# A change to a kernel

A Trainium2 kernel in raw Bass. Each change is traced through the code before it is run; then its result is given, and at the end why.

## The inputs

From the reference program:

~~~python
D_MODEL = 1024
BATCH = 1
SEQ = 256
DEPTH = 2
HEAD_DIM = 64
D_MIX = D_MODEL
A_WIDTH = D_MIX // 4
A_GROUPS = A_WIDTH // HEAD_DIM
CHUNK = 128
B_WIDTH = D_MIX // 2
B_HEADS = B_WIDTH // HEAD_DIM
DILATED_PATTERNS = ((128, 1), (512, 4), (2048, 16))
C_WIDTH = D_MIX - A_WIDTH - B_WIDTH
C_HEADS = C_WIDTH // HEAD_DIM
RET_CHUNK = 128
ROPE_BASE = 10000.0
IN_COLS = 2 * A_WIDTH + 3 * B_WIDTH + 4 * C_WIDTH
N_GROUPS = 4
EXPERTS_PER_GROUP = 4
N_EXPERTS = N_GROUPS * EXPERTS_PER_GROUP
TOP_K_INNER = 2
EXPERT_HIDDEN = D_MODEL // 2
EPS = 1e-6
kernel_name = 'hybrid_gmlp_dilated_retention_hmoe'
_drawn_inputs = setup_inputs
def setup_inputs(seed: int = 0) -> dict:
    key = jax.random.key(seed)
    ks = jax.random.split(key, 20)
    L, D = DEPTH, D_MODEL
    def nrm(k, shape, scale):
        return scale * jax.random.normal(k, shape, jnp.float32)
    return {
        'x': nrm(ks[0], (BATCH, SEQ, D), 1.0),
        'norm1': 1.0 + nrm(ks[1], (L, D), 0.05),
        'w_in': nrm(ks[2], (L, D, IN_COLS), D ** -0.5),
        'a_ln_g': 1.0 + nrm(ks[3], (L, A_WIDTH), 0.05),
        'a_ln_b': nrm(ks[4], (L, A_WIDTH), 0.02),
        'a_ws': nrm(ks[5], (L, A_GROUPS, CHUNK, CHUNK), CHUNK ** -0.5),
        'a_bs': 1.0 + nrm(ks[6], (L, A_GROUPS, CHUNK), 0.1),
        'ret_gn': 1.0 + nrm(ks[7], (L, C_WIDTH), 0.05),
        'w_out': nrm(ks[8], (L, D_MIX, D), D_MIX ** -0.5),
        'norm2': 1.0 + nrm(ks[9], (L, D), 0.05),
        'router_g': nrm(ks[10], (L, D, N_GROUPS), D ** -0.5),
        'router_gb': nrm(ks[11], (L, N_GROUPS), 0.01),
        'router_e': nrm(ks[12], (L, D, N_EXPERTS), D ** -0.5),
        'router_eb': nrm(ks[13], (L, N_EXPERTS), 0.01),
        'w_gate': nrm(ks[14], (L, N_EXPERTS, D, EXPERT_HIDDEN), D ** -0.5),
        'w_up': nrm(ks[15], (L, N_EXPERTS, D, EXPERT_HIDDEN), D ** -0.5),
        'w_down': nrm(ks[16], (L, N_EXPERTS, EXPERT_HIDDEN, D), EXPERT_HIDDEN ** -0.5),
        'final_norm': 1.0 + nrm(ks[17], (D,), 0.05),
    }
def setup_inputs(seed=0):
    import zlib
    import numpy as np
    out = dict(_drawn_inputs(seed))
    spreads = {}
    factors = {'a_ln_b': 4.402, 'router_gb': 2.902}
    for name, (base, spread) in spreads.items():
        noise = np.random.default_rng([zlib.crc32(name.encode()), seed]).standard_normal(out[name].shape)
        drawn = base * np.exp(spread * noise) if base else spread * noise
        out[name] = jnp.asarray(drawn.astype(out[name].dtype))
    for name, factor in factors.items():
        out[name] = (out[name] * factor).astype(out[name].dtype)
    return out
~~~

## The kernel

This version passes the check below. Parts that the changes do not touch are left out, as marked.

~~~python
import numpy as np
import concourse.bass as bass
from concourse import mybir
from contextlib import ExitStack
F32 = mybir.dt.float32
F32R = mybir.dt.float32r
I32 = mybir.dt.int32
U32 = mybir.dt.uint32
ALU = mybir.AluOpType
ACT = mybir.ActivationFunctionType
AX = mybir.AxisListType
P = 128
D = 1024
SEQ = 256
DEPTH = 2
T = SEQ // P
DC = D // P
HD = 64
COLS = 512
HID = D // 2
HC = HID // P
A_W, B_W, C_W = D // 4, D // 2, D // 4
GROUPS, PER_GROUP = 4, 4
EXPERTS = GROUPS * PER_GROUP
PAIRS = EXPERTS // 2
SLOTS = P // 2
GROUP = 4
GROUP_SLOTS = GROUP * P
HALF_SLOTS = GROUP_SLOTS // 2
GATHER_IN = {0: (0, 1), GROUP - 1: (1, 0), GROUP + 1: (1, 1)}
# ... lines 31 to 37 stand in the diff
GELU_CUBE = 0.044715
CONST_PARTS = [("ident", P), ("ones", P), ("logc", 3 * P), ("decay", 4 * 2 * P), ("cos", SEQ), ("sin", SEQ),
               ("before", P), ("slot", SLOTS), ("index", EXPERTS), ("causal", P)]
CONST_AT, _n = {}, 0
for _name, _w in CONST_PARTS:
    CONST_AT[_name] = (_n, _n + _w)
    _n += _w
CONST_COLS = _n
CONST_FIRST = 2 * P
def constant_table():
    c = np.zeros((P, CONST_COLS), np.float32)
    def put(name, v):
        a, b = CONST_AT[name]
        c[:, a:b] = v.reshape(P, b - a)
    i = np.arange(P)
    put("ident", np.eye(P))
    def logc(t, s):
        d = t[:, None] - s[None, :]
        n = ((d >= 0) & (d <= 128)) * 1.0 + ((d >= 0) & (d % 4 == 0)) + ((d >= 0) & (d % 16 == 0))
        return np.where(n > 0, np.log(np.maximum(n, 1)), NEG)
    put("logc", np.concatenate([logc(i, i), logc(i + P, np.arange(SEQ))], 1))
    g = 1.0 - 2.0 ** (-5.0 - np.arange(4))
    dist = np.concatenate([i[None, :] - i[:, None], P + i[None, :] - i[:, None]], 1)
    put("decay", np.where(dist[:, None, :] >= 0, g[None, :, None] ** np.maximum(dist, 0)[:, None, :], 0) * HD ** -0.5)
# ... lines 62 to 72 left out
class Signal:
    def __init__(self, sem, turn, start=0):
        self.sem, self.turn, self.start = sem, turn, start
    def at(self, i, k):
        return i * self.turn + (k + self.start)
    def item(self, g0, i, k):
        return g0 * self.turn + (i * self.turn + k + self.start)
    def group(self, g0, q, k):
        return (g0 >> 2) * self.turn + (q * self.turn + k + self.start)
def hybrid_trunk(nc, x_in, norm1, w_in, a_ln_g, a_ln_b, a_ws, a_bs, ret_gn, w_out, norm2, router_g, router_gb,
                 router_e, router_eb, w_gate, w_up, w_down, final_norm, table, out):
    ctx = ExitStack()
    with ctx:
# ... lines 86 to 99 left out
        piece_hi = [over("piece_hi0", [P, DC, COLS], gate_a_at + 4 * 2 * DC * SEQ)]
# ... lines 101 to 104 left out
        lo_homes = [over(f"piece_lo{s}", [P, DC, COLS], at) for s, at in
                    enumerate((up_at, up_at + 4 * DC * COLS, down_at, down_at + 4 * DC * COLS))]
# ... lines 107 to 115 left out
        piece_hi.append(over("piece_hi1", [P, DC, COLS], nc.sbuf_base - 4 * DC * GROUP_SLOTS))
# ... lines 117 to 121 left out
        at = 0
# ... lines 123 to 191 left out
        psum = ctx.enter_context(nc.psum_tensor("psum", [P, 8, 512], F32))
# ... lines 193 to 204 left out
        squared, summed = signal("squared", 1 + 2 * T), signal("summed", 1)
# ... lines 206 to 245 left out
        scattered, x_added = signal("scattered", 4), signal("x_added", 4, 3)
# ... lines 247 to 259 left out
        PIECE_AFTER = {ZA: BQ + 1, CQK: BK + 1, CVG: ZA + 1, BV: CVG + 1}
        PIECE_COL = {BQ: 2 * A_W, BK: 2 * A_W + B_W, CQK: 2 * A_W + 3 * B_W, ZA: 0, BV: 2 * A_W + 2 * B_W,
                     CVG: 2 * A_W + 3 * B_W + 2 * C_W}
        SPLIT = {BK: 0, ZA: 1, CQK: 2, CVG: 3, BV: 4, 6: 5, 7: 6}
        HI_BUFFER = {BK: 1, ZA: 0, CQK: 1, CVG: 0, BV: 1, 6: 0, 7: 1}
        HI_AFTER = {CQK: BK + 1, CVG: ZA + 1, BV: CQK + 1, 6: CVG + 1, 7: BV + 1}
        def gather_out(q, b, c):
            if (q, b) == (0, 0):
                return psum[:, 4 + c // 2, c % 2 * HALF_SLOTS:(c % 2 + 1) * HALF_SLOTS]
            return psum[:, GATHER_BANKS[q, b][c % 4], 0:HALF_SLOTS]
        def gathered_count(b, c):
            return b * DC + c + 1
        def half_slots(b):
            return slice(b * HALF_SLOTS, (b + 1) * HALF_SLOTS)
        def tokens_ready(eng, g0, q, b, c):
            if (q, b) == (0, 0):
                eng.wait_ge(xT_ready.sem, xT_ready.group(g0, q, c + 1))
            elif c % 2 == 0:
                eng.wait_ge(xT_ready.sem, xT_ready.group(g0, q, b * DC + c + 2))
            elif q == 0:
                eng.wait_ge(xT_ready_d.sem, xT_ready_d.group(g0, q, c + 1))
            else:
                eng.wait_ge(xT_ready_d.sem, xT_ready_d.group(g0, q, b * DC // 2 + c // 2 + 1))
        def piece_arrived(eng, l, j):
            eng.wait_ge(piece_loaded[j].sem, piece_loaded[j].at(l, 16))
        OUT_BANK = ((3, 7), (0, 1))
        def added_bank(i, n, t):
            return 4 + 2 * n + t if i == PAIRS - 1 else 6 + t
        MIXED_BANK = (4, 2)
        block = ctx.enter_context(nc.Block())
        @block.sync
        def _(sp):
            x_tiles = x_in.rearrange("b (t p) d -> p (b t) d", p=P)
            for t in range(T):
                sp.dma_start(x[:, t], x_tiles[:, t]).then_inc(x_loaded[t].sem, 16)
            for l in range(DEPTH):
                first = 0 if l == 0 else sp.value_load(items[0:1, 1:2], min_val=0, max_val=4 * PAIRS * DEPTH)
                def load_piece(j, src):
                    if l == 0 and j < 4:
                        pass
                    elif j < 2:
                        sp.wait_ge(upped.sem, upped.at(first, 0))
                    elif j < 4:
                        sp.wait_ge(downed.sem, downed.at(first, 0))
                    else:
                        sp.wait_ge(projected.sem, projected.at(l, j - 3))
                    settle(sp)
                    if j == BQ:
                        for b in range(2):
                            half = slice(None), slice(4 * b, 4 * b + 4), slice(None)
                            sp.dma_start(piece[j][half], src[half]).then_inc(bq_loaded[b].sem, 16)
                        return
                    sp.dma_start(piece[j], src).then_inc(piece_loaded[j].sem, 16)
                def load_halves(dst, src, loaded, used, g, q, back=0, quarter=None):
                    quarters = dst.shape[2] // 4
# ... lines 315 to 330 left out
                for j in range(6):
                    load_piece(j, w_in_p[bass.ds(l, 1), :, :, PIECE_COL[j]:PIECE_COL[j] + COLS]
# ... lines 333 to 335 left out
                for n in range(2):
# ... lines 337 to 342 left out
                    load_piece(6 + n, w_out_p[bass.ds(l, 1), :, :, n * COLS:(n + 1) * COLS]
# ... lines 344 to 347 left out
                load_experts(up_w, up_d, up_loaded, upped, first, l * PAIRS, 1)
                sp.wait_ge(attended.sem, attended.at(l, 2))
                settle(sp)
                load_experts(gate_w[0], gate_d, gate_loaded[0], None, None, l * PAIRS)
                load_experts(gate_w[1], gate_d, gate_loaded[1], None, None, l * PAIRS + 1, experts=(0,))
                for n in range(2):
                    sp.wait_ge(out_done.sem, out_done.at(l, T + n + 1))
                    settle(sp)
                    load_experts(down_w, down_d, down_loaded, None, None, l * PAIRS, experts=(n,))
                    if n == 0:
                        load_experts(gate_w[1], gate_d, gate_loaded[1], None, None, l * PAIRS + 1, experts=(1,))
                sp.wait_ge(items_ready.sem, items_ready.at(l, 1))
                settle(sp)
                last = sp.value_load(items[0:1, 1:2], min_val=PAIRS, max_val=4 * PAIRS * DEPTH)
                def pair(g):
                    return sp.snap((g & (PAIRS - 1)) + l * PAIRS)
# ... lines 364 to 369 left out
                load_gate(first + 2, 0)
                load_up(first + 1)
                load_down(first + 1)
                load_gate(first + 3, 1)
                load_up(first + 2)
                load_down(first + 2)
                load_up(first + 3, quarter=up_last)
                load_down(first + 3, quarter=down_last)
                with sp.Fori(first + 4, last, 4) as g0:
# ... lines 379 to 386 left out
            for n in range(2):
                for t in range(T):
                    sp.wait_ge(out_ready[t].sem, n + 1)
                    sp.dma_start(out_t[:, t, n * COLS:(n + 1) * COLS], h[:, t, n * COLS:(n + 1) * COLS]).then_inc(out_stored[t].sem, 16)
# ... lines 391 to 393 left out
        def _(pool):
# ... lines 395 to 407 left out
            for l in range(DEPTH):
# ... lines 409 to 419 left out
                if l == DEPTH - 1:
# ... lines 421 to 423 left out
            pool.wait_ge(decayed.sem, decayed.at(DEPTH - 1, 1))
            pool.dma_start(C("decay"), final_norm.rearrange("(a n) -> a n", a=1).to_broadcast([P, D])).then_inc(final_loaded.sem, 16)
        @block.scalar
        def _(act):
            act.dma_start(const[:, 0:CONST_FIRST], table[:, 0:CONST_FIRST]).then_inc(ident_loaded.sem, 16)
            def square(t, dst):
                act.activation(dst[:], x[:, t, :], ACT.Square, accum_out=sumsq[:, t:t + 1]).then_inc(squared.sem, 1)
            act.wait_ge(last_zeroed.sem, 1)
            act.activation(tables[:], last_f[:], ACT.Tanh)
            for l in range(DEPTH):
                first = 0 if l == 0 else act.value_load(items[0:1, 1:2], min_val=0, max_val=4 * PAIRS * DEPTH)
# ... lines 435 to 459 left out
                        ins = act.activation(scores[:, j, P:3 * P], scores[:, j, P:3 * P], ACT.Exp,
                                             bias=nmax[:, k, 4 + j:5 + j], scale=-1.0, accum_out=denom[:, k, 4 + j:5 + j])
                    if j == 3:
                        ins.then_inc(exped.sem, 1)
                def copy_probs(k):
                    act.wait_ge(probs_turned.sem, probs_turned.at(l, k + 1))
                    for b in (range(3) if k == 0 else (0, 2)):
                        ins = act.activation(probsT[:, k, b].rearrange("p j t -> p (j t)"), psum[:, 4 + b, :], ACT.Copy)
                    ins.then_inc(probs_copied_a.sem, 1)
                last_half = slice(None), slice(DC // 2, DC)
                act.wait_ge(gain1_loaded.sem, gain1_loaded.at(l, 16))
                for b in range(2):
                    act.wait_ge(turned.sem, turned.at(l, b + 1))
                    for c in range(4 * b, 4 * b + 4):
                        ins = act.activation(hT_first[:, c, 0:P], psum[:, 4 + b, (c % 4) * P:(c % 4 + 1) * P], ACT.Copy, scale=gain1[:, c:c + 1])
                    ins.then_inc(turn_copied_a.sem, 1)
                act.wait_ge(turn_copied_d.sem, turn_copied_d.at(l, 2))
                act.wait_ge(turn_copied_a.sem, turn_copied_a.at(l, 2))
                first_half = slice(None), slice(0, DC // 2)
                act.activation(hT_parts[0][last_half], hT_first[last_half], ACT.Copy).then_inc(hT_hi_ready.sem, 1)
                act.wait_ge(bq_loaded[1].sem, bq_loaded[1].at(l, 16))
                act.activation(piece_hi[0][last_half], piece[BQ][last_half], ACT.Copy).then_inc(bq_hi_ready.sem, 1)
                act.activation(hT_parts[0][first_half], hT_first[first_half], ACT.Copy).then_inc(hT_hi_ready.sem, 1)
                split_hi(BK)
# ... lines 484 to 490 stand in the diff
                split_hi(ZA)
                act.wait_ge(rstd_in_ready.sem, rstd_in_ready.at(l, 1))
                copy_tokens_of(BK, 0)
                split_hi(CQK)
                copy_piece(ZA, za[:, 0, :], rstd_in[:, 0:1])
                act.wait_ge(proj_copied_d.sem, proj_copied_d.at(l, ZA + 1))
                act.wait_ge(proj_copied_a.sem, proj_copied_a.at(l, ZA))
                act.activation(work0[:], za.rearrange("p t n -> p (t n)"), ACT.Square).then_inc(gelu_squared.sem, 1)
                exps(0)
                act.wait_ge(gelu_arg.sem, gelu_arg.at(l, 1))
                act.activation(work1[:], work0[:], ACT.Tanh, scale=GELU_CUBE * float(np.sqrt(2.0 / np.pi))).then_inc(gelu_tanh.sem, 1)
                split_hi(CVG)
                copy_tokens_of(CQK, 1)
                copy_probs(0)
                act.wait_ge(tokens_turned.sem, tokens_turned.at(l, 2))
                act.activation(qkc.rearrange("p c t -> p (c t)"), psum[:, PIECE_BANK[CQK]:PIECE_BANK[CQK] + 2, :].rearrange("p b n -> p (b n)"),
                               ACT.Copy).then_inc(proj_copied_a.sem, 1)
                split_hi(BV)
                def mixed_hi(dst, bank):
                    act.activation(dst, psum[:, bank, :].rearrange("p (c t) -> p c t", c=2), ACT.Copy).then_inc(hT_hi_ready.sem, 1)
                def mixed_hi_tiles(chunks, bank):
                    act.activation(mix[0][:, :, chunks, :], psum[:, bank, :].rearrange("p (c t q) -> p t c q", c=2, t=T),
                                   ACT.Copy).then_inc(hT_hi_ready.sem, 1)
# ... lines 514 to 532 left out
                def round_mixed(t, n):
                    half = slice(n * COLS, (n + 1) * COLS)
                    act.activation(x_hi[:, t, :, n * SLOTS:(n + 1) * SLOTS], x[:, t, half].rearrange("p (q c) -> p c q", c=DC),
                                   ACT.Copy).then_inc(x_hi_ready.sem, 1)
                for t in range(T):
                    for n in range(2):
                        half = slice(n * COLS, (n + 1) * COLS)
                        act.wait_ge(x_mixed.sem, x_mixed.at(l, 2 * t + n + 1))
                        act.activation(work1[:, half], x[:, t, half], ACT.Square, accum_out=half_sums[:, t, n:n + 1]).then_inc(squared.sem, 1)
# ... lines 542 to 548 left out
                last = act.alloc_register(f"act_last{l}")
                def copy_pick(g0, i):
                    act.wait_ge(pick_turned.sem, pick_turned.item(g0, i, 1))
                    act.activation(slot_scales[:, i % 2, :], psum[:, 5, 0:2], ACT.Copy)
                    act.activation(pickT[:, i % 2].rearrange("p t n -> p (t n)"), psum[:, 4, 0:SEQ], ACT.Copy).then_inc(pickT_ready.sem, 1)
                def copy_tokens(g0, q, b, chunks=range(DC)):
                    first = (q, b) == (0, 0)
                    for c in chunks if first else chunks[::2]:
                        act.wait_ge(gathered.sem, gathered.group(g0, q, gathered_count(b, c | 1 if first else c)))
                        act.activation(xT[:, c, half_slots(b)], gather_out(q, b, c), ACT.Copy,
                                       scale=gain2[:, c:c + 1]).then_inc(xT_ready.sem, 1 if first else 2)
                def item(g0, i):
                    act.wait_ge(pickT_ready.sem, pickT_ready.item(g0, i, 1))
                    act.wait_ge(gated.sem, gated.item(g0, i, 2))
                    act.activation(sig, psum[:, 0, :], ACT.Tanh, scale=slot_scales[:, i % 2, 0:1]).then_inc(gate_tanh.sem, 1)
                    if i == 0:
                        copy_tokens(g0, *GATHER_IN[i], range(0, DC // 2))
                    act.wait_ge(he_turned.sem, he_turned.item(g0, i, 1))
                    act.activation(heT.rearrange("p c n -> p (c n)"), psum[:, 0, :], ACT.Copy).then_inc(heT_ready.sem, 1)
                    if i in GATHER_IN:
                        copy_tokens(g0, *GATHER_IN[i], range(DC // 2 if i == 0 else 0, DC))
                    if i < PAIRS - 1:
                        copy_pick(g0, i + 1)
                    for n, summed_up in ((0, y_summed.item(g0, i, 1)), (1, downed.item(g0, i, 2))):
                        act.wait_ge((y_summed, downed)[n].sem, summed_up)
                        act.activation(y_hi[:, n * COLS:(n + 1) * COLS], psum[:, 2 + n, :], ACT.Copy).then_inc(y_hi_ready.sem, 1)
                act.reg_mov(last, 4 * PAIRS * DEPTH)
                with act.Fori(first, last, PAIRS) as g0:
                    copy_tokens(g0, 0, 0)
                    copy_pick(g0, 0)
                    for i in range(PAIRS):
                        item(g0, i)
                        if i == 0:
# ... lines 582 to 591 stand in the diff
            act.wait_ge(last_rstd.sem, 1)
            for n in range(2):
                half = slice(n * COLS, (n + 1) * COLS)
                act.activation(h[:, 0, half], work1[:, half], ACT.Copy, scale=rstd[:, 0:1]).then_inc(out_ready[0].sem, 1)
        @block.tensor
        def _(pe):
            for used in (gated, upped, downed, pick_turned):
                for _ in range(used.start):
                    pe.nop().then_inc(used.sem, 1)
            ident = C("ident")
            pe.wait_ge(ident_loaded.sem, 16)
            pe.wait_ge(range_zeroed.sem, 1)
            for l in range(DEPTH):
                prev = 0 if l == 0 else pe.value_load(items[0:1, 1:2], min_val=0, max_val=4 * PAIRS * DEPTH)
                def turn(src, t, bank):
                    for b in range(2):
                        for c in range(4 * b, 4 * b + 4):
                            ins = pe.transpose(psum[:, bank + b, (c % 4) * P:(c % 4 + 1) * P], src[:, t, c::DC], ident)
                        ins.then_inc(turned.sem, 1)
                def three_products(j, o, t, wait=False, between=None, chunks=range(DC)):
                    w = piece_hi[HI_BUFFER[j]], piece_lo[j]
                    parts = ((0, 0), (1, 0), (0, 1))
                    for c in chunks:
                        if between is not None and c == DC // 2:
# ... lines 616 to 699 left out
                                cols = slice((2 * j + k) * HD, (2 * j + k + 1) * HD)
                                o = psum[k * HD:(k + 1) * HD, 4 + j // 2, (j % 2) * SEQ:(j % 2 + 1) * SEQ]
                                if tile == 0:
                                    pe.matmul(o.rearrange("p (b t) -> p b t", b=2), vb[:, 0, cols], probsT[:, b, 0:2, 2 * k + j % 2, :],
                                              start=True, stop=False)
                                else:
                                    ins = pe.matmul(o[:, P:SEQ], vb[:, 1, cols], probsT[:, b, 2, 2 * k + j % 2, :], start=False, stop=True)
                    ins.then_inc(attended.sem, 1)
                def turn_mix(first, bank):
                    for c in range(2):
                        for t in range(T):
                            k = 2 * c + t
                            ins = pe.transpose(psum[:, bank, k * P:(k + 1) * P], h[:, t, (first + c) * P:(first + c + 1) * P], ident)
                    ins.then_inc(turned.sem, 1)
                def retain():
                    pe.wait_ge(decayed.sem, decayed.at(l, 1))
                    for j in range(4):
                        v = slice(j * HD, (j + 1) * HD)
                        pe.matmul(psum[:, 2, j * HD:(j + 1) * HD], decay_first[:, j, 0:P], vgc[:, 0, v], start=True, stop=True)
                        o = psum[:, 2, (4 + j) * HD:(5 + j) * HD]
                        pe.matmul(o, decay_first[:, j, P:SEQ], vgc[:, 0, v], start=True, stop=False)
                        ins = pe.matmul(o, decay_last[:, j, :], vgc[:, 1, v], start=False, stop=True)
                    ins.then_inc(retained.sem, 1)
                for t in range(T):
# ... lines 724 to 730 stand in the diff
                for g in range(4):
                    ins = pe.transpose(psum[:, 7, g * P:(g + 1) * P], ws[:, g, :], ident)
                ins.then_inc(ws_turned.sem, 1)
                project(BK)
                pe.wait_ge(ws_masked.sem, ws_masked.at(l, 1))
                project(ZA, lambda: turn_tokens(0, 6))
                score(0)
                project(CQK)
                turn_probs(0)
                turn_tokens(1, PIECE_BANK[CQK])
                def spatial():
                    pe.wait_ge(vn_ready.sem, vn_ready.at(l, 1))
                    for g in range(4):
                        ins = pe.matmul(psum[:, 7, :].rearrange("p (t n) -> p t n", t=T)[:, :, g * HD:(g + 1) * HD], wsT[:, g, :],
                                        za[:, :, A_W + g * HD:A_W + (g + 1) * HD], start=True, stop=True)
                    ins.then_inc(spatial_done.sem, 1)
                project(CVG, spatial, lambda: score(1))
                pe.wait_ge(rotated.sem, rotated.at(l, 1))
                pe.wait_ge(masked.sem, masked.at(l, 16))
                for c in range(2):
                    for tile in range(2):
                        for j in range(2):
                            rows = slice(HD * j, HD * (j + 1))
                            q, kk = rot[rows, c, :], rot[rows, 2 + c, :]
# ... lines 755 to 795 left out
                pe.matmul(psum[:, 0, 32:32 + EXPERTS], C("before"), asg[:, 0, :], start=True, stop=True).then_inc(first_ranked.sem, 1)
                turn_mixed(1)
                last = pe.alloc_register(f"pe_last{l}")
                def rank_rest(g0):
                    pe.wait_ge(assigned.sem, assigned.at(l, T))
                    pe.matmul(psum[:, 0, 48:48 + EXPERTS], C("before"), asg[:, 1, :], start=True, stop=False)
                    pe.matmul(psum[:, 0, 48:48 + EXPERTS], C("ones"), asg[:, 0, :], start=False, stop=True).then_inc(ranked.sem, PAIRS // 2)
                def count_tokens(g0):
                    pe.matmul(psum[:, 2, 0:EXPERTS], C("ones"), asg[:, 0, :], start=True, stop=False)
                    pe.matmul(psum[:, 2, 0:EXPERTS], C("ones"), asg[:, 1, :], start=False, stop=True).then_inc(ranked.sem, PAIRS // 2)
                def gather_first(g0):
                    experts = slice(0, GROUP)
                    pe.wait_ge(x_added.sem, x_added.item(g0, 0, 0))
# ... lines 809 to 811 left out
                    route(1).then_inc(second_routed.sem, PAIRS)
# ... lines 813 to 822 left out
                    for _ in range(WARM):
# ... lines 824 to 833 left out
                def gather(g0, i, chunks=range(DC)):
                    q, b = GATHER_IN[i]
                    experts = slice(b * GROUP, (b + 1) * GROUP)
                    for c in chunks:
                        if c == 0:
                            pe.wait_ge(pickT_ready.sem, pickT_ready.item(g0, i, 1))
                        if c == 3 and i > 0:
                            pe.wait_ge(heT_ready.sem, heT_ready.item(g0, i, 1))
# ... lines 842 to 860 left out
                def scatter_last(g0, i):
                    for n in range(2):
                        for part, ready in ((y_hi, y_hi_ready), (y_lo, y_lo_ready)):
                            pe.wait_ge(ready.sem, ready.item(g0, i, n + 1))
                            for t in range(T):
                                if part is y_hi:
                                    pe.wait_ge(x_added.sem, x_added.item(g0, i, t - 1))
                                ins = pe.matmul(psum[:, added_bank(i, n, t), :], pickT[:, i % 2, t, :], part[:, n * COLS:(n + 1) * COLS],
                                                start=(part is y_hi), stop=(part is y_lo))
                                if part is y_lo:
                                    ins.then_inc(scattered.sem, 1)
                def scatter(g0, i, halves=(0, 1)):
                    for n in halves:
                        pe.wait_ge(y_hi_ready.sem, y_hi_ready.item(g0, i, n + 1))
                        pe.wait_ge(y_lo_ready.sem, y_lo_ready.item(g0, i, n + 1))
                        for t in range(T):
                            pe.wait_ge(x_added.sem, x_added.item(g0, i, 2 * n + t - 1))
                            for part in (y_hi, y_lo):
                                ins = pe.matmul(psum[:, added_bank(i, n, t), :], pickT[:, i % 2, t, :], part[:, n * COLS:(n + 1) * COLS],
                                                start=(part is y_hi), stop=(part is y_lo))
                            ins.then_inc(scattered.sem, 1)
                def item(g0, i):
# ... lines 883 to 909 left out
                    pe.wait_ge(he_ready.sem, he_ready.item(g0, i, 1))
# ... lines 911 to 915 left out
                    pe.wait_ge(pickT_ready.sem, pickT_ready.item(g0, i, 1))
# ... lines 917 to 920 left out
                    if i < PAIRS - 1:
                        turn_pick(g0, i + 1)
                    pe.wait_ge(heT_ready.sem, heT_ready.item(g0, i, 1))
                    def down_part(n, chunks):
                        for c in chunks:
                            for e in range(2):
                                ins = pe.matmul(psum[e * SLOTS:(e + 1) * SLOTS, 2 + n, :], heT[:, c, e * SLOTS:(e + 1) * SLOTS],
                                                down_w[:, e, c, n * COLS:(n + 1) * COLS], start=(c == 0), stop=(c == HC - 1))
# ... lines 929 to 932 left out
                    pe.wait_ge(y_lo_ready.sem, y_lo_ready.item(g0, i, -1))
                    down_part(0, (0, 1))
                    pe.wait_ge(y_lo_ready.sem, y_lo_ready.item(g0, i, 0))
# ... lines 936 to 946 left out
                pe.reg_mov(last, 4 * PAIRS * DEPTH)
                with pe.Fori(prev, last, PAIRS) as g0:
                    gather_first(g0)
                    for i in range(PAIRS):
                        item(g0, i)
                        if i == 0:
                            pe.wait_ge(items_ready.sem, items_ready.at(l, 1))
                            pe.reg_load(last, items[0:1, 1:2])
                    scatter_last(g0, PAIRS - 1)
        @block.vector
        def _(dve):
            V = nc.vector
            def inverse_roots(m, link, first=0):
                part = slice(None), slice(first, m)
                link(V.tensor_scalar(guess_bits[part], meansq[part].bitcast(I32), -0.5, ROOT_MAGIC, ALU.mult, ALU.add))
                y0 = guess_bits[part].bitcast(F32)
                for n in range(3):
                    link(V.scalar_tensor_tensor(newton[part], y0, -0.5, meansq[part], ALU.mult, ALU.mult))
                    link(V.tensor_tensor(newton[part], newton[part], y0, ALU.mult))
                    ins = V.scalar_tensor_tensor(rstd[part], newton[part], 1.5, y0, ALU.add, ALU.mult)
# ... lines 967 to 975 left out
            for k in range(x_added.start):
                V.memset(more[:, k:k + 1], 0.0).then_inc(x_added.sem, 1)
            for k in range(y_lo_ready.start):
                V.memset(rstd_sq[:, k:k + 1], 0.0).then_inc(y_lo_ready.sem, 1)
            def square():
                V.tensor_tensor_reduce(out=h[:, 1, :], in0=x[:, 1, :], in1=x[:, 1, :], scale=1.0, scalar=0.0,
                                       op0=ALU.mult, op1=ALU.add, accum_out=sumsq[:, 1:2]).then_inc(summed.sem, 1)
# ... lines 983 to 987 left out
            for l in range(DEPTH):
# ... lines 989 to 1005 left out
                def mask(k):
# ... lines 1007 to 1009 left out
                    for j in range(4):
                        cols = slice((j % 2) * P, (j % 2 + 1) * P)
                        V.tensor_tensor_reduce(out=scores[:, j, 0:P], in0=psum[:, 6 + j // 2, cols], in1=logq[:, 0:P], scale=q_scale[:, 0:1],
                                               scalar=-3 * NEG, op0=ALU.add, op1=ALU.min, accum_out=nmax[:, k, j:j + 1]).then_inc(masked.sem, 1)
                        cols = slice((j % 2) * SEQ, (j % 2 + 1) * SEQ)
                        V.tensor_tensor_reduce(out=scores[:, j, P:3 * P], in0=psum[:, 4 + j // 2, cols], in1=logq[:, P:3 * P], scale=q_scale[:, 1:2],
                                               scalar=-3 * NEG, op0=ALU.add, op1=ALU.min, accum_out=nmax[:, k, 4 + j:5 + j]).then_inc(masked.sem, 1)
# ... lines 1017 to 1034 left out
                def pick_part(q, t, half):
                    first = GROUP * half
                    experts = slice(2 * GROUP * q + first, 2 * GROUP * q + first + GROUP)
                    V.tensor_tensor(pick[:, t, first:first + GROUP], C("slot").unsqueeze(1).to_broadcast([P, GROUP, SLOTS]),
                                    r["rank"][:, t, experts].unsqueeze(2).to_broadcast([P, GROUP, SLOTS]), ALU.is_equal).then_inc(picked.sem, 1)
                def pick_group(g0, q):
                    dve.wait_ge(pick_turned.sem, pick_turned.item(g0, GROUP * q, 0))
# ... lines 1042 to 1044 left out
                def split_x(t, n):
                    part = slice(None), t, slice(None), slice(n * SLOTS, (n + 1) * SLOTS)
                    dve.wait_ge(x_hi_ready.sem, x_hi_ready.at(l, 2 * t + n + 1))
                    V.tensor_tensor(x_lo[part], x[:, t, n * COLS:(n + 1) * COLS].rearrange("p (q c) -> p c q", c=DC), x_hi[part].bitcast(F32),
                                    ALU.subtract).then_inc(x_lo_ready.sem, 1)
                def cut_ranks(g0, q):
                    rk = r["rank"][:, :, 2 * GROUP * q:2 * GROUP * (q + 1)]
                    dve.wait_ge(picked.sem, picked.group(g0, q + l, 2 * T))
                    V.tensor_scalar(rk, rk, -float(SLOTS), None, ALU.add).then_inc(ranks_cut.sem, 1)
# ... lines 1054 to 1069 left out
                dve.wait_ge(squared.sem, squared.at(l, 1))
                dve.wait_ge(summed.sem, summed.at(l, 1))
                link(V.tensor_scalar(meansq[:, 0:T], sumsq[:], 1.0 / D, EPS, ALU.mult, ALU.add))
# ... lines 1073 to 1094 left out
                V.scalar_tensor_tensor(work0[:], work0[:], 1.0 / GELU_CUBE, zf, ALU.add, ALU.mult).then_inc(gelu_arg.sem, 1)
                norm_probs(0)
                dve.wait_ge(gelu_tanh.sem, gelu_tanh.at(l, 1))
                V.scalar_tensor_tensor(zf, work1[:], 1.0, zf, ALU.add, ALU.mult).then_inc(gelu_done.sem, 1)
# ... lines 1099 to 1106 left out
                link(V.tensor_scalar(meansq[:, 0:T], moments[:, :, 1], 4 * EPS, None, ALU.add))
# ... lines 1108 to 1112 left out
                for t in range(T):
                    v = za[:, t, A_W:2 * A_W]
                    ins = V.scalar_tensor_tensor(v, v, rstd[:, t:t + 1], ln_b[:], ALU.mult, ALU.add)
# ... lines 1116 to 1121 left out
                for t in range(T):
                    link(V.tensor_tensor(w0[:, t], psum[:, 7, t * A_W:(t + 1) * A_W].rearrange("p (g d) -> p g d", g=4),
                                         bs[:].unsqueeze(2).to_broadcast([P, 4, HD]), ALU.add))
# ... lines 1125 to 1132 left out
                V.tensor_tensor(rot[:], rot[:], partner, ALU.add).then_inc(rotated.sem, 1)
# ... lines 1134 to 1150 left out
                link(V.scalar_tensor_tensor(sgate[:], work2.rearrange("p (t n) -> p t n", t=T), 1.0, vgc[:, :, C_W:2 * C_W], ALU.add, ALU.mult))
# ... lines 1152 to 1156 left out
                link(V.tensor_reduce(gsum[:], o, AX.X, ALU.add))
                link(V.scalar_tensor_tensor(cen, gsum[:].unsqueeze(2).to_broadcast([P, 8, HD]), -1.0 / HD, o, ALU.mult, ALU.add))
                link(V.tensor_tensor(sq, cen, cen, ALU.mult))
                link(V.tensor_reduce(gsum[:], sq, AX.X, ALU.add))
                link(V.tensor_scalar(meansq[:], gsum[:], 1.0 / HD, EPS, ALU.mult, ALU.add))
# ... lines 1162 to 1171 left out
                def add_mixed(t, n):
                    dve.wait_ge(out_done.sem, out_done.at(l, 2 * t + n + 1))
                    xs = x[:, t, n * COLS:(n + 1) * COLS]
                    V.tensor_tensor(xs, psum[:, OUT_BANK[n][t], :], xs, ALU.add).then_inc(x_mixed.sem, 1)
                def first_mean(t):
                    dve.wait_ge(squared.sem, squared.at(l, 2 + 2 * t))
                    link(V.tensor_scalar(mean_half[:, t:t + 1], half_sums[:, t, 0:1], 1.0 / D, EPS, ALU.mult, ALU.add))
                def tile_root(t):
                    dve.wait_ge(squared.sem, squared.at(l, 3 + 2 * t))
                    link(V.scalar_tensor_tensor(meansq[:, t:t + 1], half_sums[:, t, 1:2], 1.0 / D, mean_half[:, t:t + 1], ALU.mult, ALU.add))
                    link(inverse_roots(t + 1, link, t))
                def choose(t):
                    if t == 0:
                        dve.wait_ge(routed.sem, routed.at(l, 1))
                    else:
                        dve.wait_ge(second_routed.sem, second_routed.item(prev, 0, PAIRS))
# ... lines 1188 to 1190 left out
                    link(V.scalar_tensor_tensor(logits, psum[:, t, 0:ROUTE], rstd[:, t:t + 1], rb[:], ALU.mult, ALU.add))
# ... lines 1192 to 1194 left out
                    link(V.scalar_tensor_tensor(R["sel"].rearrange("p (g e) -> p g e", g=GROUPS),
                                                R["gout"].unsqueeze(2).to_broadcast([P, GROUPS, PER_GROUP]), NEG,
                                                experts.rearrange("p (g e) -> p g e", g=GROUPS), ALU.mult, ALU.add))
# ... lines 1198 to 1201 left out
                    V.tensor_tensor(R["assign"], R["oh"][:, 0:EXPERTS], R["oh"][:, EXPERTS:2 * EXPERTS], ALU.add).then_inc(assigned.sem, 1)
# ... lines 1203 to 1207 left out
                def tile_rank(t):
                    link(V.scalar_tensor_tensor(r["rank"][:, t, :], psum[:, 0, 32 + EXPERTS * t:32 + EXPERTS * (t + 1)], 1.0, r["assign"][:, t, :],
                                                ALU.add, ALU.mult))
                prev = 0 if l == 0 else dve.value_load(items[0:1, 1:2], min_val=0, max_val=4 * PAIRS * DEPTH)
# ... lines 1212 to 1223 left out
                dve.wait_ge(pick_turned.sem, pick_turned.item(prev, 0, 0))
# ... lines 1225 to 1228 left out
                dve.wait_ge(ranked.sem, ranked.item(prev, 0, PAIRS // 2))
# ... lines 1230 to 1234 left out
                def combine_weights():
                    dve.wait_ge(route_exps.sem, route_exps.at(l, 1))
                    V.tensor_scalar(R["e1"], R["e"], 1.0, None, ALU.add)
                    link(V.tensor_reduce(R["gsum"], R["gexp"], AX.X, ALU.add))
                    V.reciprocal(R["gw"], R["gsum"])
                    link(V.reciprocal(R["w1"], R["e1"]))
                    link(V.tensor_tensor(R["w1"], R["w1"], R["gw"], ALU.mult))
                    V.tensor_tensor(R["cw"], R["oh"][:, :, 0:EXPERTS], r["w1"][:].to_broadcast([P, T, EXPERTS]), ALU.mult)
                    link(V.tensor_tensor(R["w2"], R["w1"], R["e"], ALU.mult))
                    V.tensor_scalar(token_scales[:, :, :, 0], rstd[:, 0:T].unsqueeze(2).to_broadcast([P, T, EXPERTS]), 0.5, None, ALU.mult)
                    link(V.scalar_tensor_tensor(rstd_sq[:], rstd[:, 0:T], 0.5, rstd[:, 0:T], ALU.mult, ALU.mult))
                    link(V.tensor_tensor(R["t1"], R["oh"][:, :, EXPERTS:2 * EXPERTS], r["w2"][:].to_broadcast([P, T, EXPERTS]), ALU.mult))
                    link(V.tensor_tensor(R["cw"], R["cw"], R["t1"], ALU.add))
                    V.tensor_tensor(token_scales[:, :, :, 1], R["cw"], rstd_sq[:].unsqueeze(2).to_broadcast([P, T, EXPERTS]),
                                    ALU.mult).then_inc(scales_ready.sem, 1)
                def count_items():
                    dve.wait_ge(ranked.sem, ranked.item(prev, 0, PAIRS))
                    link(V.tensor_reduce(fullest[:], psum[:, 2, 0:EXPERTS], AX.X, ALU.max))
                    V.tensor_copy(items[:, 0:1], last_f[:])
                    for k in range(3):
                        ins = V.tensor_scalar(more[:, k:k + 1], fullest[:], SLOTS * (k + 1) + 0.5, float(PAIRS), ALU.is_gt, ALU.mult)
                    link(ins)
                    link(V.tensor_reduce(more_sum[:], more[:], AX.X, ALU.add))
# ... lines 1258 to 1269 stand in the diff
                    dve.wait_ge(gate_open.sem, gate_open.item(g0, i, 1))
                    dve.wait_ge(upped.sem, upped.item(g0, i, 2))
                    V.scalar_tensor_tensor(he, sig, slot_scales[:, i % 2, 1:2], psum[:, 1, :], ALU.mult, ALU.mult).then_inc(he_ready.sem, 1)
                    if i > 0:
                        add_items(g0, i - 1)
                    if i == GROUP - 2:
                        pick_group(g0, 1)
                        cut_ranks(g0, 1)
                    if i == PAIRS - 1:
                        pick_group(g0 + PAIRS, 0)
                        cut_ranks(g0 + PAIRS, 0)
                    if i in GATHER_IN:
                        q, b = GATHER_IN[i]
                        for c in range(1, DC, 2):
                            dve.wait_ge(gathered.sem, gathered.group(g0, q, gathered_count(b, c)))
                            V.tensor_scalar(xT[:, c, half_slots(b)], gather_out(q, b, c), gain2[:, c:c + 1], None,
                                            ALU.mult).then_inc(xT_ready_d.sem, 2 if q == 0 else 1)
                    for n in range(2):
                        dve.wait_ge(y_hi_ready.sem, y_hi_ready.item(g0, i, n + 1))
                        ys = slice(n * COLS, (n + 1) * COLS)
                        V.tensor_tensor(y_lo[:, ys], psum[:, 2 + n, :], y_hi[:, ys].bitcast(F32), ALU.subtract).then_inc(y_lo_ready.sem, 1)
                R = {k: t[:] for k, t in r.items()}
                count_items()
                cut_ranks(prev, 0)
                combine_weights()
                assert step[0] == VSTEPS, ("VSTEPS", step[0])
                dve.wait_ge(items_ready.sem, items_ready.at(l, 1))
                settle(dve)
                last = dve.value_load(items[0:1, 1:2], min_val=PAIRS, max_val=4 * PAIRS * DEPTH)
                with dve.Fori(prev, last, PAIRS) as g0:
                    for i in range(PAIRS):
                        item(g0, i)
                    add_items(g0, PAIRS - 1)
                dve.wait_ge(x_added.sem, x_added.at(last, 0))
            step = [0]
            def link(ins):
                step[0] += 1
                ins.then_inc(v_last.sem, 1)
# ... lines 1308 to 1314 stand in the diff
            inverse_roots(T, link).then_inc(last_rstd.sem, 1)
            dve.wait_ge(last_rstd.sem, 1)
            for n in range(2):
                half = slice(n * COLS, (n + 1) * COLS)
                V.scalar_tensor_tensor(h[:, 1, half], x[:, 1, half], rstd[:, 1:2], C("decay")[:, half],
                                       ALU.mult, ALU.mult).then_inc(out_ready[1].sem, 1)
NAMES = ["x", "norm1", "w_in", "a_ln_g", "a_ln_b", "a_ws", "a_bs", "ret_gn", "w_out", "norm2", "router_g", "router_gb",
         "router_e", "router_eb", "w_gate", "w_up", "w_down", "final_norm"]
def kernel(**inputs):
    import concourse.bacc as bacc
    from concourse.bass_utils import run_bass_kernel_spmd as run
    nc = bacc.Bacc("TRN2", target_bir_lowering=False, num_devices=1)
    arrays, args = {}, []
    for name in NAMES:
        a = np.ascontiguousarray(inputs[name])
        arrays[f"in_{name}"] = a
        args.append(nc.dram_tensor(f"in_{name}", a.shape, mybir.dt.from_np(a.dtype), kind="ExternalInput").ap())
    arrays["table"] = constant_table()
    args.append(nc.dram_tensor("table", (P, CONST_COLS), F32, kind="ExternalInput").ap())
    args.append(nc.dram_tensor("out", (1, SEQ, D), F32, kind="ExternalOutput").ap())
    hybrid_trunk(nc, *args)
    return run(nc, [arrays], core_ids=[0]).results[0]["out"]
~~~

## The check

Each version is built for the chip and then run in the instruction-level simulator with its race detector on. The run must end, and the outputs must be finite and agree with the reference within bounds. A version can fail by a data race, a semaphore race, a deadlock, NaN or inf, wrong values, a read of memory that it has not written, or a refusal by the build. The simulator fills memory that was never written with NaN and refuses most reads of bytes that still belong to an earlier tile.

## Change 1, to the kernel above

~~~diff
--- before.py
+++ after.py
@@ -31,7 +31,7 @@
 GATHER_BANKS = {(0, 1): (4, 5, 6, 7), (1, 0): (4, 5, 1, 0), (1, 1): (4, 5, 1, 0)}
 ROUTE = GROUPS + EXPERTS
 PADS = 8 - GROUPS
-WARM = 3
+WARM = 2
 EPS = 1e-6
 NEG = -1e30
 ROOT_MAGIC = float(0x5f3759df)
@@ -484,7 +484,7 @@
                 if l == 0:
                     act.wait_ge(x_loaded[0].sem, 16)
                 else:
-                    act.wait_ge(x_added.sem, x_added.at(first, -1))
+                    act.wait_ge(x_added.sem, x_added.at(first, -2))
                 square(0, work0)
                 act.wait_ge(projected.sem, projected.at(l, BQ + 1))
                 act.activation(qkb[:, 0:2, :], psum[:, 0:2, 0:SEQ], ACT.Copy).then_inc(proj_copied_a.sem, 1)
@@ -582,10 +582,10 @@
                             act.wait_ge(items_ready.sem, items_ready.at(l, 1))
                             act.reg_load(last, items[0:1, 1:2])
             last = act.value_load(items[0:1, 1:2], min_val=PAIRS, max_val=4 * PAIRS * DEPTH)
-            for n in range(2):
-                for t in range(T):
+            for t in range(T):
+                for n in range(2):
                     half = slice(n * COLS, (n + 1) * COLS)
-                    act.wait_ge(x_added.sem, x_added.at(last, 2 * n + t - 3))
+                    act.wait_ge(x_added.sem, x_added.at(last, 2 * t + n - 3))
                     act.activation(work0[:, half] if t == 0 else h[:, 1, half], x[:, t, half], ACT.Square,
                                    accum_out=half_sums[:, t, n:n + 1]).then_inc(squared.sem, 1)
             act.wait_ge(gained.sem, 1)
@@ -724,7 +724,7 @@
                     if l == 0:
                         pe.wait_ge(x_loaded[t].sem, 16)
                     else:
-                        pe.wait_ge(x_added.sem, x_added.at(prev, t - 1))
+                        pe.wait_ge(x_added.sem, x_added.at(prev, 2 * t - 2))
                     turn(x, t, 4 + 2 * t)
                 project(BQ)
                 pe.wait_ge(ws_loaded.sem, ws_loaded.at(l, 16))
@@ -1258,12 +1258,11 @@
                     link(V.scalar_tensor_tensor(last_f[:], last_f[:], float(PAIRS), more_sum[:], ALU.add, ALU.add))
                     V.tensor_copy(items[:, 1:2], last_f[:]).then_inc(items_ready.sem, 1)
                 def add_items(g0, i):
-                    for n in range(2):
-                        for t in range(T):
-                            k = 2 * n + t
-                            dve.wait_ge(scattered.sem, scattered.item(g0, i, k + 1))
-                            xs = x[:, t, n * COLS:(n + 1) * COLS]
-                            V.tensor_tensor(xs, psum[:, added_bank(i, n, t), :], xs, ALU.add).then_inc(x_added.sem, 1)
+                    for n, t in ((0, 0), (1, 0), (0, 1), (1, 1)) if i == PAIRS - 1 else ((0, 0), (0, 1), (1, 0), (1, 1)):
+                        k = 2 * n + t
+                        dve.wait_ge(scattered.sem, scattered.item(g0, i, k + 1))
+                        xs = x[:, t, n * COLS:(n + 1) * COLS]
+                        V.tensor_tensor(xs, psum[:, added_bank(i, n, t), :], xs, ALU.add).then_inc(x_added.sem, 1)
                 def item(g0, i):
                     dve.wait_ge(gate_tanh.sem, gate_tanh.item(g0, i, 1))
                     V.scalar_tensor_tensor(sig, sig, 1.0, psum[:, 0, :], ALU.add, ALU.mult).then_inc(gate_open.sem, 1)
@@ -1308,7 +1307,7 @@
                 dve.wait_ge(v_last.sem, step[0])
             dve.wait_ge(final_loaded.sem, 16)
             V.tensor_tensor(work1[:], x[:, 0, :], C("decay"), ALU.mult).then_inc(gained.sem, 1)
-            dve.wait_ge(squared.sem, squared.at(DEPTH, T))
+            dve.wait_ge(squared.sem, squared.at(DEPTH, 2 * T - 1))
             link(V.tensor_scalar(mean_half[:], half_sums[:, :, 0], 1.0 / D, EPS, ALU.mult, ALU.add))
             dve.wait_ge(squared.sem, squared.at(DEPTH, 2 * T))
             link(V.scalar_tensor_tensor(meansq[:, 0:T], half_sums[:, :, 1], 1.0 / D, mean_half[:], ALU.mult, ALU.add))
~~~

### Trace

1. The hunks, in order.
   - `WARM = 3` becomes 2, so the count of `for _ in range(WARM)` in PE's `gather_first` drops by one.
   - ScalarE, layer 1: the wait before `square(0, work0)` becomes `x_added.at(first, -2)`, was -1.
   - ScalarE, final part: the squares run t outer, n inner, with wait `2 * t + n - 3`.
   - PE, layer 1: the wait before `turn(x, t, 4 + 2 * t)` becomes `x_added.at(prev, 2 * t - 2)`, was `t - 1`. PSUM banks 4 to 7.
   - VectorE `add_items`: for `i == PAIRS - 1` the order of (n, t) becomes (0,0), (1,0), (0,1), (1,1); other pairs keep the old order.
   - VectorE, final part: `squared.at(DEPTH, T)` becomes `squared.at(DEPTH, 2 * T - 1)`.

2. WARM. The loop body is left out, so what each trip issues cannot be read. Only the trip count changes, and no printed line outside that loop uses WARM. No fault can be based on it.

3. Numbers for `x_added`: `signal("x_added", 4, 3)`, so `at(i, k) = 4i + k + 3`. Three memsets of `more` supply the start value of 3. After N items all adds give 4N + 3. Before the last item's adds the count is 4N - 1; its four adds bring it to 4N, 4N+1, 4N+2, 4N+3.

4. ScalarE wait in layer 1. `at(first, -2) = 4*first + 1`, with `first` the item total of layer 0. With `first` = 8 that is 33, reached after two adds of the last pair. In the new order those are (0,0) and (1,0), that is `x[:, 0, 0:512]` and `x[:, 0, 512:1024]`. `square(0, ...)` reads `x[:, t, :]` with t = 0 only. The wait covers precisely what is read.

5. The new order inside `add_items` against `scattered`. Waits for the last pair are k + 1 = 1, 3, 2, 4. `scatter_last` increments on the `y_lo` matmuls in the order (n=0,t=0), (0,1), (1,0), (1,1), so value 3 means that (1,0) is written, and value 2 is met by then. Could waiting for 3 before freeing bank 5 deadlock? `scatter_last` waits for `y_hi_ready`, `y_lo_ready` and `x_added.item(g0, i, t - 1)`. The largest of the last is `item(g0, i, 0) = 4(g0+i) + 3`, which the previous pair's four adds supply. `y_lo` for n = 1 is written in VectorE's `item`, ahead of `add_items(g0, PAIRS - 1)`. No cycle.

6. Banks in `scatter_last`: `added_bank` gives `4 + 2 * n + t` for the last pair, else `6 + t`. Banks 6 and 7 at n = 1 follow pair 6's reads. Pair 6 keeps the old order, so count -1 (three adds) covers its last bank 6 read, (1,0), and count 0 covers bank 7. This part holds. On a further Fori trip `gather_first` starts with `x_added.item(g0, 0, 0)`, all four adds, so the new order is unseen there.

7. PE wait in layer 1. Waits: t = 0 is `at(prev, -2) = 4*prev + 1`; t = 1 is `at(prev, 0) = 4*prev + 3`. Data side for t = 0: `turn` reads `src[:, t, c::DC]` with t = 0, all columns. Adds (0,0) and (1,0) are done at 4*prev + 1, so the SBUF reads of x are ordered.

8. Are the PSUM banks that `turn(x, 0, 4)` writes free at that count? `turn` writes `psum[:, bank + b, ...]` for b in 0, 1: four transposes into bank 4, four into bank 5. The last pair's adds read these banks:
   - (0,0): 4 + 0 + 0 = bank 4, count to 4*prev.
   - (1,0): 4 + 2 + 0 = bank 6, count to 4*prev + 1.
   - (0,1): 4 + 0 + 1 = bank 5, count to 4*prev + 2.
   - (1,1): 4 + 2 + 1 = bank 7, count to 4*prev + 3.

   PE is released at 4*prev + 1, when bank 4 and bank 6 have been read. Bank 5 is still to be read by `V.tensor_tensor(xs, psum[:, added_bank(i, n, t), :], xs, ALU.add)` with (0,1). In the old version the order was banks 4, 5, 6, 7 and the wait needed three adds, so banks 4 and 5 were both read.

9. Does anything else hold PE back from bank 5? Inside `turn`, printed whole, there is no wait between b = 0 and b = 1. The loop over t has just the `x_added` wait in the layer 1 branch. PE's own last work is `scatter_last`, which produced bank 5 and does not depend on the last pair's adds. The `value_load` of `prev` reads `items`, written long before by `count_items`. `ident_loaded` and `range_zeroed` are waited for once at the start. PE's earlier waits concern earlier adds. VectorE's third add waits only for `scattered`, which says that bank 5 is written, not that PE will stay off it. So the PE write of bank 5 and the VectorE read of it are unordered. Four transposes into bank 4 come first, but time is no order. The Trainium skill's PSUM page says that TensorE writing and VectorE reading one bank and quadrant at once is a collision that the hardware does not arbitrate, and that a semaphore must guard the bank.

10. Is the place reached? `DEPTH = 2`, so l = 1 takes the `else` branch on every run. The transposes cover all 128 partitions and all 512 columns of bank 5, as does the add, so the overlap is full.

11. t = 1: `turn(x, 1, 6)` writes banks 6 and 7 after all four adds. Ordered.

12. Final ScalarE squares. `at(last, 2t + n - 3)` gives 4*last + 0, 1, 2, 3 for (t,n) = (0,0), (0,1), (1,0), (1,1). The matching adds in new order are (n,t) = (0,0), (1,0), (0,1), (1,1). Each square reads the half just added.

13. Final `squared` waits. `squared` has turn 5: one `square(0)` and four halves per layer. `at(2, 3) = 13` means that three final squares are done: (0,0), (0,1), (1,0). `half_sums[:, :, 0]` needs t = 0, n = 0 and t = 1, n = 0, the first and third; covered. Then 14 covers `half_sums[:, :, 1]`.

14. Weighing. The reordering is matched to x by tile everywhere, and the semaphore totals agree, so a hang is not indicated. PSUM is not matched: in layer 1 the transposes of tile 0 into bank 5 have no edge after the third add's read of bank 5. That missing edge exists on every schedule, and the race detector should report it before wrong values matter. Expected failure: a data race on PSUM bank 5 between PE and VectorE.

Verdict before the run: it fails with a data race (chance of passing: 4 in 100).

### Result

The version failed with a data race.

~~~text
PsumBankConflict: PSUM bank conflict (core 0): PE WRITE(psum) and the earlier DVE READ(psum) both use PSUM bank 5, partitions 0-31, and nothing orders them: the earlier instruction is DVE instruction #310 and engine PE is only synchronized with DVE instructions through #309.
Prior Instruction I-5870 : DVE TensorTensor wait:S[scattered]>=R[DVE_tmp_5867] out=[dt.float32@x_set+1024:[[2048, 128], [1, 512]]] in=[dt.float32@psum_set+2560:[[4096, 128], [1, 512]], dt.float32@x_set+1024:[[2048, 128], [1, 512]]] op=AluOpType.add  update:S[x_added]++1
Current Instruction I-3321 :  PE Matmult out=[dt.float32@psum_set+2560:[[4096, 128], [1, 128]]] in=[dt.float32@const_set:[[2512, 128], [1, 128]], dt.float32@x_set+4:[[2048, 128], [8, 128]]] start_tensor_calc=True stop_tensor_calc=True is_transpose=True tile_size=(128, 128) tile_position=(0, 0) 
~~~

## Trying a fix

Step 8 found this, with step 9: DVE instruction #310 is the last pair's third add, `psum_set+2560` is bank 5, and PE is synchronized only through #309, the second add. Swapping the roles of n and t in `added_bank` puts tile 0 in banks 4 and 5 and keeps the early wait.

~~~diff
--- before.py
+++ after.py
@@ -285,5 +285,5 @@
         OUT_BANK = ((3, 7), (0, 1))
         def added_bank(i, n, t):
-            return 4 + 2 * n + t if i == PAIRS - 1 else 6 + t
+            return 4 + 2 * t + n if i == PAIRS - 1 else 6 + t
         MIXED_BANK = (4, 2)
         block = ctx.enter_context(nc.Block())
~~~

The last pair's adds now read banks 4, 5, 6, 7 in order, so two adds free both banks of `turn(x, 0, 4)`. `scatter_last` now writes bank 6 second, at n = 0 and t = 1, but its wait `item(g0, i, 0)` already covers all four adds of pair 6. Bank 5 moves later. No semaphore count changes. The remaining risk is a left-out line that relies on the old banks, or on `WARM`; it seems small. Chance of passing: 90 in 100.

The patched version passed the check.

The pass confirms that two adds now free both banks of `turn(x, 0, 4)`; the simulator gave it, and the patched version was not run on a chip. The patch cures the fault: all hunks stay and no wait is added. Restoring `t - 1` in PE's wait would also cure it, but would give up the start after two adds. `WARM = 2` passed only together with the rest, so no run tested it alone.

## Why change 1 failed

The deciding rule is on the Trainium skill's PSUM page: a TensorE write and a VectorE read of one bank and quadrant need a semaphore between them. The hardware does not arbitrate: where the two overlap on a chip, it raises a collision error and the read can return wrong data (not run here). Before the change, three adds in the bank order 4, 5, 6, 7 had to be counted first, which covered both banks.

The trace in hindsight. Step 8 decided it, by listing the bank of each add beside the banks that `turn` writes. The message bears out step 9's claim that nothing else holds PE back from bank 5, although many PE lines between the layer's start and the `turn` loop are left out. Step 2, on `WARM`, rested on a left-out loop body, and the failing run leaves it open; the patched version keeps the reduced count and passes. That pass likewise gives no sign of a fault in the final squares and their waits, steps 12 and 13.

To carry over. When a wait count is lowered or the counted operations are reordered, list which PSUM bank each operation has released at that count, not only which SBUF data is ready.
